# A change to a kernel

A Trainium2 kernel in raw Bass. Each change is traced through the code before it is run; then its result is given, and at the end why.

## The inputs

From the reference program:

~~~python
D_MODEL = 1024
BATCH = 1
SEQ = 256
DEPTH = 2
CHUNK = 64
Q_BLOCK = 128
N_MEM = 256
H_A = 4
DQK_A = 64
DV_A = 2 * DQK_A
H_B = 4
DH_B = 64
LEFT_CHUNKS = 8
REL_MAX = 128
H_C = 4
DH_C = 64
H_IDX = 8
D_IDX = 64
TOPK_MAX = 256
D_MIX = H_A * DV_A + H_B * DH_B + H_C * DH_C
SPLITS = (H_A * 2 * DQK_A, H_A * 2 * DQK_A, H_A * DV_A,
          H_B * DH_B, H_B * DH_B, H_B * DH_B,
          H_C * DH_C, H_C * DH_C, H_C * DH_C,
          H_IDX * D_IDX, D_IDX, H_IDX)
N_IN = sum(SPLITS)
H_X = 4
DH_X = D_MODEL // H_X
D_FF = 2816
N_EXPERTS = 8
TOP_K = 2
D_FF_E = 3584
ALPHA = (2.0 * DEPTH) ** 0.25
BETA = (8.0 * DEPTH) ** -0.25
LN_EPS = 1e-5
RMS_EPS = 1e-6
NEG_INF = -1e30
kernel_name = "hybrid_chunk_causal_diff_band_dsa_moe_encoder"
_drawn_inputs = setup_inputs
def setup_inputs(seed: int = 0) -> dict:
    key = jax.random.key(seed)
    ks = jax.random.split(key, 27)
    def nrm(k, shape, scale):
        return jax.random.normal(k, shape, jnp.float32) * scale
    n_dense = (DEPTH + 1) // 2
    n_moe = DEPTH // 2
    return {
        'x': nrm(ks[0], (BATCH, SEQ, D_MODEL), 1.0),
        'mem': nrm(ks[1], (BATCH, N_MEM, D_MODEL), 1.0),
        'w_in': nrm(ks[2], (DEPTH, D_MODEL, N_IN), D_MODEL ** -0.5),
        'lam_q1': nrm(ks[3], (DEPTH, DQK_A), 0.1),
        'lam_k1': nrm(ks[4], (DEPTH, DQK_A), 0.1),
        'lam_q2': nrm(ks[5], (DEPTH, DQK_A), 0.1),
        'lam_k2': nrm(ks[6], (DEPTH, DQK_A), 0.1),
        'diff_norm_g': 1.0 + nrm(ks[7], (DEPTH, DV_A), 0.02),
        'rel_bias': nrm(ks[8], (DEPTH, H_B, 2 * REL_MAX + 1), 0.1),
        'w_out': nrm(ks[9], (DEPTH, D_MIX, D_MODEL), D_MIX ** -0.5 * BETA),
        'ln1_g': 1.0 + nrm(ks[10], (DEPTH, D_MODEL), 0.02),
        'ln1_b': nrm(ks[11], (DEPTH, D_MODEL), 0.02),
        'xattn_wq': nrm(ks[12], (DEPTH, D_MODEL, D_MODEL), D_MODEL ** -0.5),
        'xattn_wk': nrm(ks[13], (DEPTH, D_MODEL, D_MODEL), D_MODEL ** -0.5),
        'xattn_wv': nrm(ks[14], (DEPTH, D_MODEL, D_MODEL), D_MODEL ** -0.5),
        'xattn_wo': nrm(ks[15], (DEPTH, D_MODEL, D_MODEL), D_MODEL ** -0.5 * BETA),
        'ln2_g': 1.0 + nrm(ks[16], (DEPTH, D_MODEL), 0.02),
        'ln2_b': nrm(ks[17], (DEPTH, D_MODEL), 0.02),
        'ffn_w1': nrm(ks[18], (n_dense, D_MODEL, D_FF), D_MODEL ** -0.5),
        'ffn_w3': nrm(ks[19], (n_dense, D_MODEL, D_FF), D_MODEL ** -0.5),
        'ffn_w2': nrm(ks[20], (n_dense, D_FF, D_MODEL), D_FF ** -0.5 * BETA),
        'moe_router': nrm(ks[21], (n_moe, D_MODEL, N_EXPERTS), D_MODEL ** -0.5),
        'moe_w1': nrm(ks[22], (n_moe, N_EXPERTS, D_MODEL, D_FF_E), D_MODEL ** -0.5),
        'moe_w3': nrm(ks[23], (n_moe, N_EXPERTS, D_MODEL, D_FF_E), D_MODEL ** -0.5),
        'moe_w2': nrm(ks[24], (n_moe, N_EXPERTS, D_FF_E, D_MODEL), D_FF_E ** -0.5 * BETA),
        'ln3_g': 1.0 + nrm(ks[25], (DEPTH, D_MODEL), 0.02),
        'ln3_b': nrm(ks[26], (DEPTH, D_MODEL), 0.02),
    }
def setup_inputs(seed=0):
    import zlib
    import numpy as np
    out = dict(_drawn_inputs(seed))
    spreads = {}
    factors = {'diff_norm_g': 5.533, 'rel_bias': 7.602}
    for name, (base, spread) in spreads.items():
        noise = np.random.default_rng([zlib.crc32(name.encode()), seed]).standard_normal(out[name].shape)
        drawn = base * np.exp(spread * noise) if base else spread * noise
        out[name] = __import__('jax').numpy.asarray(drawn.astype(out[name].dtype))
    for name, factor in factors.items():
        out[name] = (out[name] * factor).astype(out[name].dtype)
    return out
~~~

## The kernel

This version passes the check below. Parts that the changes do not touch are left out, as marked.

~~~python
import math
from contextlib import ExitStack
import numpy as np
import concourse.bass as bass
from concourse import mybir
P = 128
F32 = mybir.dt.float32
F32R = mybir.dt.float32r
BF16 = mybir.dt.bfloat16
I32 = mybir.dt.int32
ALU = mybir.AluOpType
ACT = mybir.ActivationFunctionType
# ... lines 13 to 22 left out
LN_EPS, RMS_EPS = 1e-5, 1e-6
# ... lines 24 to 28 left out
class Signal:
    def __init__(self, sem, per_layer, step=1):
        self.sem, self.per_layer, self.step = sem, per_layer, step
    def wait(self, eng, layer, count):
        eng.wait_ge(self.sem, layer * (self.per_layer * self.step) + count * self.step)
def after(eng, sem, count):
    eng.wait_ge(sem, count + 1)
class Order:
    def __init__(self, eng, sem):
        self.eng, self.sem, self.base, self.n = eng, sem, 0, 0
    def link(self, ins):
        self.n += 1
        ins.then_inc(self.sem, 1)
        self.eng.wait_ge(self.sem, self.base + self.n)
PLAN = [
    ("tile", "HT0", "a"), ("tile", "HT1", "v"), ("tile", "HT2", "a"), ("tile", "HT3", "v"),
    ("tile", "KI", "v"), ("tile", "QI0", "a"), ("tile", "QI1", "a"),
# ... lines 46 to 55 left out
    ("scores", "B1"), ("scores", "C1"), ("max", "B1"), ("max", "C1"), ("exp", "B1"), ("exp", "C1"),
    ("tile", "VA1", "a"), ("tile", "OA0", "v"), ("tile", "OA1", "v"),
    ("tile", "KX0", "a"), ("tile", "TB0", "a"), ("tile", "TC0", "v"),
# ... lines 59 to 66 stand in the diff
    ("tile", "VX0", "a"), ("over", 0), ("tile", "VX1", "a"), ("over", 1),
# ... lines 68 to 74 stand in the diff
TILES = [(x[1], x[2]) for x in PLAN if x[0] == "tile"]
TILE_AT = {name: i for i, (name, _) in enumerate(TILES)}
LAST = {name: "v" if who == "s" else who for name, who in TILES}
TAKEN = {w: [n for n, _ in TILES if LAST[n] == w] for w in "av"}
PARTED = [n for n, who in TILES if who == "s" or n[:2] in ("HT", "HX", "HF")]
GROUPS = [x[1] for x in PLAN if x[0] == "scores"]
PIECES = [x[1] if x[0] == "tile" else f"{x[1]}{x[2]}" for x in PLAN
          if x[0] == "acc" or x[0] == "tile" and x[1][0] in "QKV"]
PIECE_AT = {name: i for i, name in enumerate(PIECES)}
PIECE = 2048
SLOTS = 3
def through(group):
    return GROUPS.index("C0" if group == "B0" else group) + 1
def hybrid_encoder(nc, x, mem, w_in, lam_q1, lam_k1, lam_q2, lam_k2, diff_norm_g, rel_bias, w_out,
                   ln1_g, ln1_b, xattn_wq, xattn_wk, xattn_wv, xattn_wo, ln2_g, ln2_b,
                   ffn_w1, ffn_w3, ffn_w2, moe_router, moe_w1, moe_w3, moe_w2, ln3_g, ln3_b, out):
    _, SEQ, D = x.shape
    N_MEM = mem.shape[1]
    DEPTH = w_in.shape[0]
    N_IN = w_in.shape[2]
    D_FF = ffn_w1.shape[2]
    N_EXPERTS, D_FF_E = moe_w1.shape[1], moe_w1.shape[3]
    KT = D // P
    TB = SEQ // P
    ALPHA = (2.0 * DEPTH) ** 0.25
    assert (SEQ, N_MEM, D, TB, KT, DEPTH) == (256, 256, 1024, 2, 8, 2)
    HALF = D // 2
# ... lines 102 to 116 left out
    PAIRS = D_FF // (2 * P)
    assert PAIRS % 2 == 1 and PAIRS * 2 * P == D_FF
    FIRST = [0, len(PIECES) + 3 * PAIRS]
    ALL = FIRST[1] + len(PIECES)
    EXTRA = (2 * SEQ - 1) // (P + 1)
    assert EXTRA == 3 and TB == 2
    with ExitStack() as ctx:
        def sb(name, shape, dt=F32):
            return ctx.enter_context(nc.sbuf_tensor(name, shape, dt))
        def sem(name):
            return ctx.enter_context(nc.semaphore(name))
# ... lines 128 to 130 left out
        for name, n in (("RAW", SLOTS * PIECE), ("SPH", SLOTS * PIECE), ("SPL", SLOTS * PIECE),
                        ("QK", M_ALL * SEQ), ("VN", TB * D), ("KX", KT * N_MEM), ("VX", TB * D),
                        ("XTH", KT * SEQ), ("XTL", KT * SEQ), ("YMH", KT * N_MEM), ("YML", KT * N_MEM),
                        ("E", 3072), ("PT", 3072), ("H", TB * D)):
# ... lines 135 to 144 left out
        H = over("H", [P, TB, D])
# ... lines 146 to 171 left out
        st = sb("st", [P, TB, 2, 6])
        mv = sb("mv", [P, TB, 2])
        var = sb("var", [P, TB])
# ... lines 175 to 179 left out
        sums = sb("sums", [P, 8, 8])
# ... lines 181 to 235 left out
        S2H = {"a": over("S2ah", [P, PIECE], F32R, "H")[:], "b": over("S2bh", [P, PIECE], F32R, "E", PIECE)[:]}
# ... lines 237 to 258 left out
        before = sb("before", [P, P])
# ... lines 260 to 311 left out
        turned_lo = Signal(sem("turned_lo"), 12)
# ... lines 313 to 321 left out
        sum_done = Signal(sem("sum_done"), 12)
        var_ready = Signal(sem("var_ready"), 8)
        rstd_ready = Signal(sem("rstd_ready"), 8)
        norm_done = Signal(sem("norm_done"), 6)
        resid_done = Signal(sem("resid_done"), 3)
        ffn_g = sem("ffn_g")
        ffn_silu = sem("ffn_silu")
        ffn_u = sem("ffn_u")
        ffn_hidden = sem("ffn_hidden")
# ... lines 331 to 336 stand in the diff
        hi1, hi3 = by_place("hi1"), by_place("hi3")
        lo1, lo3 = by_place("lo1"), by_place("lo3")
# ... lines 339 to 372 left out
        def used(eng, g):
            layer = g >= FIRST[1]
            i = g - FIRST[layer]
            if i >= len(PIECES):
                p, part = (i - len(PIECES) + 1) // 3, (i - len(PIECES) + 1) % 3
                if i == FIRST[1] - 1:
                    eng.wait_ge(ffn_down, PAIRS)
                elif i == len(PIECES):
                    eng.wait_ge(ffn_g, 1)
                elif i == len(PIECES) + 1:
                    eng.wait_ge(ffn_u, 1)
                elif part == 0:
                    eng.wait_ge(ffn_g, p + 1)
                elif part == 1:
                    eng.wait_ge(ffn_down, p)
# ... lines 388 to 396 left out
        def is_small(g):
            return g in FIRST
# ... lines 399 to 405 left out
        def _(sp):
            for b in range(TB):
                sp.dma_start(N[:, b, :], x[0, b * P:(b + 1) * P, :]).then_inc(s_x, 16)
            def load(slot, dst, src):
                sp.dma_start(dst, src).then_inc(raw_loaded[slot], 16)
            def layer_pieces(layer):
                where = {"QI": (w_in, C_QI), "QA": (w_in, C_QA), "KA": (w_in, C_KA), "QB": (w_in, C_QB),
                         "KB": (w_in, C_KB), "VB": (w_in, C_VB), "QC": (w_in, C_QC), "KC": (w_in, C_KC),
                         "VC": (w_in, C_VC), "VA": (w_in, C_VA), "KX": (xattn_wk, 0), "VX": (xattn_wv, 0),
                         "WO": (w_out, 0), "QX": (xattn_wq, 0), "WX": (xattn_wo, 0)}
                for i, name in enumerate(PIECES):
                    g = FIRST[layer] + i
                    if g >= SLOTS:
                        sp.wait_ge(lo_done, g - SLOTS + 1)
                    if name == "KI":
# ... lines 421 to 425 left out
            def feed_forward():
                def piece(slot, w, k, held):
                    sp.wait_ge(lo_done, held)
                    dst = RAW[:, slot * PIECE:(slot + 1) * PIECE]
                    if w is ffn_w2:
                        load(slot, by_rows(dst), w[0][k, :].rearrange("(f p) n -> p f n", p=P))
                    else:
                        load(slot, by_tiles(dst), w[0][:, k].rearrange("(t p) n -> p t n", p=P))
                g = len(PIECES)
                piece(g % SLOTS, ffn_w1, slice(0, 2 * P), g - 2)
                piece((g + 1) % SLOTS, ffn_w3, slice(0, 2 * P), g - 1)
                with sp.Fori(1, PAIRS) as p:
                    now, one_before = bass.ds(p * (2 * P), 2 * P), bass.ds((p - 1) * (2 * P), 2 * P)
                    piece((g + 2) % SLOTS, ffn_w1, now, p * 3 + (g - 3))
                    piece((g + 3) % SLOTS, ffn_w2, one_before, p * 3 + (g - 2))
                    piece((g + 4) % SLOTS, ffn_w3, now, p * 3 + (g - 1))
                g = FIRST[1] - 1
                piece(g % SLOTS, ffn_w2, slice(D_FF - 2 * P, D_FF), g - 2)
# ... lines 444 to 446 left out
            def expert_weights(e, n):
                def up(c, j):
                    col = bass.ds(j * (2 * FE) + (0 if c == "a" else FE), FE)
                    after(sp, lo1[c], n * STEPS + j)
                    sp.dma_start(by_tiles(flat["R1" + c][:]), moe_w1[0, e][:, col].rearrange("(t p) n -> p t n", p=P)
                                 ).then_inc(loaded1[c], 16)
                    after(sp, lo3[c], n * STEPS + j)
                    sp.dma_start(by_tiles(flat["R3" + c][:]), moe_w3[0, e][:, col].rearrange("(t p) n -> p t n", p=P)
                                 ).then_inc(loaded3[c], 16)
# ... lines 456 to 460 left out
                up("a", 0)
                with sp.Fori(0, STEPS - 1) as j:
                    up("b", j)
                    down("a", j)
                    up("a", j + 1)
                    down("b", j)
                up("b", STEPS - 1)
# ... lines 468 to 471 left out
            sp.wait_ge(lo_done, ALL)
# ... lines 473 to 477 left out
            for b in range(TB):
                sp.dma_start(out[0, b * P:(b + 1) * P, :], H[:, b, :]).then_inc(s_out, 16)
            sp.wait_ge(s_out, 16 * TB)
        @block.gpsimd
        def _(pool):
# ... lines 483 to 489 left out
            for i, (gg, bb) in enumerate([(ln3_g, ln3_b), (ln1_g, ln1_b), (ln2_g, ln2_b)]):
                r = i * 2 * KT
                first, layers = (KT, 1) if i == 0 else (0, DEPTH)
                for rows, src in ((rows_g, gg), (rows_b, bb)):
                    pool.dma_start(rows[r + first:r + 2 * KT, :],
# ... lines 495 to 535 left out
            def to_rstd(n, layer, v, out_, width):
                var_ready.wait(pool, layer, n)
                g.tensor_tensor(out_, v, mhalf[:, 0:width], ALU.pow).then_inc(rstd_ready.sem, 1)
            for layer in range(DEPTH):
# ... lines 540 to 544 left out
                for i, (gg, bb) in enumerate(lns):
# ... lines 546 to 551 left out
                    for b in range(TB):
                        to_rstd(3 + 2 * i + b, layer, var[:, b:b + 1], rstd[:, b:b + 1], 1)
        @block.tensor
        def _(pe):
# ... lines 556 to 587 left out
            def parts(g):
                pe.wait_ge(lo_done, g + 1)
                return cut(SPH, g), cut(SPL, g)
# ... lines 591 to 605 stand in the diff
                    r = slice(b * P, (b + 1) * P)
                    for t in range(KT):
                        last = mm3(bank[:, SEQ + b * 8:SEQ + b * 8 + 8], XTH[:, t, r], XTL[:, t, r],
                                   WH[:, t, P:P + 8], WL[:, t, P:P + 8], t == 0, t == KT - 1)
                ready(last)
            def project_turned(name, g, XH, XL, layer):
                bank = begin(name, layer)
                WH, WL = [by_tiles(w) for w in parts(g)]
# ... lines 614 to 619 stand in the diff
            def rows_product(dsts, g, XH, XL):
                WH, WL = [by_tiles(w) for w in parts(g)]
# ... lines 622 to 631 left out
            def accumulate(name, layer):
# ... lines 633 to 642 left out
                for last in rows_product(dsts, FIRST[layer] + PIECE_AT[name], XTH, XTL):
                    last.then_inc(acc_ready.sem, 1)
            def group_free(group, layer):
# ... lines 646 to 655 left out
                else:
                    sum_done.wait(pe, layer, 4)
            def made(ins):
                ins.then_inc(scores_ready.sem, 1)
            def index_dots(b, layer):
                if b == 1:
                    for name in ("KI", "QI0", "QI1"):
                        taken(name, layer)
                    sum_done.wait(pe, layer, 0)
# ... lines 665 to 716 left out
            def scores_x(b, layer):
                if b == 0:
                    for name in ("QX2", "QX3", "KX3"):
# ... lines 720 to 777 left out
                    last = turn(bank[:, m * P:(m + 1) * P], N[:, b, (off + m) * P:(off + m + 1) * P])
                ready(last)
# ... lines 780 to 790 stand in the diff
                elif kind == "KX":
                    project_turned(name, g, YMH, YML, layer)
# ... lines 793 to 811 left out
            def body(layer):
                pe.wait_ge(ffn_hidden, layer * PAIRS)
                for step in PLAN:
                    kind, name = step[0], step[1]
# ... lines 816 to 818 left out
                        index_dots(name, layer)
                    elif kind == "scores":
# ... lines 821 to 837 stand in the diff
                def down(slot, split, made_, first=False, final=False):
                    pe.wait_ge(lo_done, split)
# ... lines 840 to 855 stand in the diff
                down((g + 3) % SLOTS, g + 4, 1, first=True)
                pe.wait_ge(ffn_hidden, 1)
                up((g + 4) % SLOTS, g + 5, 5, ffn_u)
                with pe.Fori(2, PAIRS) as p:
                    pe.wait_ge(ffn_silu, p)
                    up((g + 2) % SLOTS, p * 3 + g, 4, ffn_g)
                    down((g + 3) % SLOTS, p * 3 + (g + 1), p)
                    pe.wait_ge(ffn_hidden, p)
                    up((g + 4) % SLOTS, p * 3 + (g + 2), 5, ffn_u)
                g = FIRST[1] - 1
                down(g % SLOTS, g + 1, PAIRS, final=True)
            def mixture():
                pe.wait_ge(router_lo, 1)
# ... lines 869 to 874 stand in the diff
                pe.wait_ge(chosen_done, 1)
                mm(PS[:, 5, 0:8], before[:], chosen[:, 0, :], start=True, stop=True)
# ... lines 877 to 901 left out
                def up(c, which, k):
                    after(pe, (lo1 if which == 0 else lo3)[c], k + 1)
                    if which == 0:
                        after(pe, silu_done[c], k)
                    else:
                        after(pe, hidden_done[c], k)
                    WH, WL = (S1H, S1L) if which == 0 else (S3H, S3L)
                    WH, WL = by_tiles(WH[c]), by_tiles(WL[c])
                    bank = 2 + 2 * which + (c == "b")
                    for t in range(KT):
                        last = mm3(PS[:, bank, 0:FE], XGH[:, t, :], XGL[:, t, :], WH[:, t, :], WL[:, t, :],
                                   t == 0, t == KT - 1)
                    last.then_inc((g_ready if which == 0 else u_ready)[c], 1)
# ... lines 915 to 920 left out
                def down(c, k, first=False, final=False):
# ... lines 922 to 924 left out
                    for f in range(2):
                        r = slice(f * P, (f + 1) * P)
                        for half in range(2):
                            q = slice(half * HALF, (half + 1) * HALF)
                            last = mm3(PS[:, half, :], HTH[c][:, r], HTL[c][:, r], WH[:, f, q], WL[:, f, q],
                                       first and f == 0, final and f == 1)
                    last.then_inc(w2_used[c], 1)
                def start(n):
                    pe.wait_ge(gather_hi, n + 1)
                    pe.wait_ge(gather_lo, n + 1)
                    up("a", 0, n * STEPS)
                def item(n, ahead):
                    k0 = n * STEPS
                    up("a", 1, k0)
                    up("b", 0, k0)
# ... lines 940 to 945 left out
                    up("b", 1, k0)
                    pe.wait_ge(gatedT_done, n + 1)
                    down("a", k0, first=True)
                    with pe.Fori(1, STEPS) as j:
                        k = k0 + j
                        up("a", 0, k)
                        turn_hidden("b", k - 1)
                        up("a", 1, k)
                        down("b", k - 1)
                        up("b", 0, k)
                        turn_hidden("a", k)
                        up("b", 1, k)
# ... lines 958 to 964 left out
                    down("b", k, final=True)
# ... lines 966 to 969 left out
                    for i, bank in enumerate((7, 0, 1, 6)):
                        half, b = i // 2, i % 2
                        mm(PS[:, bank, :], GATEDT[:, b * P:(b + 1) * P],
                           YE[:, half * HALF:(half + 1) * HALF], start=True, stop=True
# ... lines 974 to 976 left out
                for c in "ab":
                    for signal in (g_ready, u_ready, turned_ready):
                        pe.sem_inc(signal[c], 1)
# ... lines 980 to 1025 left out
        NORM_ROW = {"HT": 0, "HX": 2, "HF": 4}
# ... lines 1027 to 1043 left out
        def _(act):
# ... lines 1045 to 1047 left out
            def split(g):
                act.wait_ge(raw_loaded[g % SLOTS], 16 * (g // SLOTS + 1))
                if g >= SLOTS:
                    used(act, g - SLOTS)
                if is_small(g):
                    for dst, src in zip(small_places(SPH, g), small_raw(g)):
                        last = high(dst, src)
                else:
                    last = high(cut(SPH, g), cut(RAW, g))
                last.then_inc(hi_done, 1)
            act.wait_ge(mem_ready, 1)
            for i in range(KT // 2):
                last = high(YMH[:, 2 * i:2 * i + 2, :].rearrange("p m t -> p (m t)"), PS[:, 1 + i, :])
# ... lines 1061 to 1067 stand in the diff
            act.wait_ge(columns_done, 3)
            act.wait_ge(dist_done, 1)
            act.wait_ge(s_table_out, 16)
# ... lines 1071 to 1105 left out
            def exps(group, layer):
                i = GROUPS.index(group)
                max_done.wait(act, layer, max(through(group), i + 1))
                for m in range(maps_of(group)):
                    last = a.activation(EV[group][:, m, :], score(group, m), ACT.Exp, bias=nmx[:, i, m:m + 1],
                                        scale=SCALE_X if group[0] == "X" else SCALE,
                                        accum_out=sums[:, i, m:m + 1])
                last.then_inc(exp_done.sem, 1)
# ... lines 1114 to 1122 stand in the diff
                        elif step[2] == "a":
                            take(name, layer)
                        elif step[2] == "s":
                            take_high(name, layer)
                    elif kind == "dots":
                        dots_ready.wait(act, layer, 2 - name)
# ... lines 1129 to 1140 stand in the diff
                    act.wait_ge(held, uses)
                    r = slice(slot * PIECE, (slot + 1) * PIECE)
                    high(SPH[:, r], RAW[:, r]).then_inc(hi_done, 1)
                def silu(p):
                    act.wait_ge(ffn_g, p + 1)
                    act.wait_ge(ffn_hidden, p)
                    a.activation(FSIL, PS[:, 4, :], ACT.Silu).then_inc(ffn_silu, 1)
                def split_hidden(p):
                    act.wait_ge(ffn_hidden, p + 1)
# ... lines 1150 to 1155 stand in the diff
                split(g + 4)
                assert (g + 2) // SLOTS == (g + 3) // SLOTS == (g + 4) // SLOTS - 1
                first = 16 * ((g + 2) // SLOTS + 1)
                with act.Fori(1, PAIRS - 1) as p:
                    silu(p)
                    split_ring((g + 2) % SLOTS, p * 16 + first, ffn_g, p + 1)
                    split_ring((g + 3) % SLOTS, p * 16 + first, ffn_down, p)
                    split_hidden(p)
                    split_ring((g + 4) % SLOTS, p * 16 + (first + 16), ffn_u, p + 1)
                silu(PAIRS - 1)
                split(FIRST[1] - 1)
# ... lines 1167 to 1173 stand in the diff
                resid_done.wait(act, 1, 2)
                for b in range(TB):
                    last = high(HRH[:, b, :], H[:, b, :])
# ... lines 1177 to 1204 left out
                def item(n, ahead):
                    k0 = n * STEPS
                    def step(c, k, last_turned, following, gates=False):
# ... lines 1208 to 1216 left out
                    step("a", k0, None, ("b", k0))
                    step("b", k0, ("a", k0), ("a", k0 + 1), gates=True)
                    with act.Fori(1, STEPS - 1) as j:
                        step("a", k0 + j, ("b", k0 + j - 1), ("b", k0 + j))
                        step("b", k0 + j, ("a", k0 + j), ("a", k0 + j + 1))
                    k = k0 + (STEPS - 1)
                    step("a", k, ("b", k - 1), ("b", k))
# ... lines 1224 to 1233 left out
                    a.activation(YE[:, 0:HALF], PS[:, 0, :], ACT.Copy).then_inc(y_act, 1)
# ... lines 1235 to 1253 left out
        def _(dve):
# ... lines 1255 to 1261 left out
            v.tensor_scalar(tail[:, P:2 * P], maskI[t8, 0:P], PT[t8, 2 * P + R - 1:2 * P + R], None,
                            ALU.add).then_inc(tail_done, 1)
# ... lines 1264 to 1276 left out
            for i in range(2):
                o.link(v.tensor_tensor(sq[:, i, :].rearrange("p (l d) -> p l d", l=DEPTH), lq[:, 2 * i],
                                       lq[:, 2 * i + 1], ALU.mult))
                last = v.tensor_reduce(lsum[:, i, :], sq[:, i, :].rearrange("p (l d) -> p l d", l=DEPTH),
                                       AX, ALU.add)
            last.then_inc(lam_ready, 1)
            dve.wait_ge(lam_exp, 1)
            for l in range(DEPTH):
                o.link(v.tensor_tensor(neglam[:, l:l + 1], lexp[:, 1, l:l + 1], lexp[:, 0, l:l + 1], ALU.subtract))
                o.link(v.tensor_scalar(neglam[:, l:l + 1], neglam[:, l:l + 1], -lam_inits[l], None, ALU.add))
            def low(dst, src, hi):
                return v.tensor_tensor(dst, src, hi, ALU.subtract)
            def split(g):
                dve.wait_ge(hi_done, g + 1)
                if is_small(g):
                    for dst, src, hi in zip(small_places(SPL, g), small_raw(g), small_places(SPH, g)):
                        last = low(dst, src, hi)
                else:
                    last = low(cut(SPL, g), cut(RAW, g), cut(SPH, g))
                last.then_inc(lo_done, 1)
            dve.wait_ge(mem_hi, 1)
            for i in range(KT // 2):
                m = slice(2 * i, 2 * i + 2)
# ... lines 1300 to 1306 stand in the diff
            dve.wait_ge(s_x, 16 * TB)
            for b in range(TB):
                o.link(v.tensor_copy(H[:, b, :], N[:, b, :]))
            setup_links = o.n
            def turned(kind, layer):
                def affine(k):
                    name = f"{kind}{k}"
                    tile_ready.wait(dve, layer, TILE_AT[name] + 1)
                    for t in range(2):
                        last = v.tensor_scalar(TURN[k][:, t * SEQ:(t + 1) * SEQ],
                                               tile_bank(name)[:, t * SEQ:(t + 1) * SEQ],
                                               column(LG, NORM_ROW[kind], layer, 2 * k + t),
                                               column(LB, NORM_ROW[kind], layer, 2 * k + t), ALU.mult, ALU.add)
                    last.then_inc(tile_taken["v"].sem, 1)
                def split_rows(k):
# ... lines 1322 to 1324 left out
                    low(lo, TURN[k], hi).then_inc(turned_lo.sem, 1)
# ... lines 1326 to 1331 left out
            def take(name, layer):
                tile_ready.wait(dve, layer, TILE_AT[name] + 1)
                bank = tile_bank(name)
                if name == "KI":
# ... lines 1336 to 1351 left out
            def select(b, part, layer):
                n = NKEYS[b]
                score, rest = isc[:, 0:n], work[:, 0:n]
                if part == 0:
                    relu_done.wait(dve, layer, 2 - b)
                    tile_taken["v"].wait(dve, layer, TAKEN["v"].index("KI") + 1)
                    selected.wait(dve, layer, b)
                    for h in range(H_IDX):
                        o.link(v.scalar_tensor_tensor(out=score, in0=DOT[b][:, place(h, H_IDX), :],
                                                      scalar=WI[:, b, h:h + 1],
                                                      in1=maskI[:, 2 * P - n:] if h == 0 else score,
                                                      op0=ALU.mult, op1=ALU.add))
# ... lines 1364 to 1382 left out
            def inverse_sums(group, layer):
# ... lines 1384 to 1386 left out
                o.link(v.reciprocal(rs[:, i, 0:n], sums[:, i, 0:n]))
                return i
            def mix_maps(b, layer):
# ... lines 1390 to 1392 left out
                o.link(v.scalar_tensor_tensor(out=mix[:], in0=pair(sums, 0), scalar=neglam[:, bass.ds(layer, 1)],
                                              in1=pair(rs, 1), op0=ALU.mult, op1=ALU.mult))
                for h in range(H_A):
                    e0, e1 = EV[group][:, h, :], EV[group][:, H_A + h, :]
                    last = v.scalar_tensor_tensor(out=e0, in0=e1, scalar=mix[:, h:h + 1], in1=e0,
                                                  op0=ALU.mult, op1=ALU.add)
                last.then_inc(probs_ready.sem, 1)
            def rows_a(b, layer):
# ... lines 1401 to 1409 left out
                o.link(v.tensor_reduce(ss[:], sq, AX, ALU.add))
                v.tensor_scalar(ss[:], ss[:], 1.0 / DV_A, RMS_EPS, ALU.mult, ALU.add).then_inc(var_ready.sem, 1)
# ... lines 1412 to 1414 left out
            def rows_bc(b, layer):
# ... lines 1416 to 1419 left out
                for g, c in (("B", 0), ("C", 256)):
# ... lines 1421 to 1424 left out
                                           ALU.mult)
                    if g == "B":
# ... lines 1427 to 1437 stand in the diff
                                ).then_inc(norm_done.sem, 1)
            def residual_sum(half, b, first, layer):
                z = H[:, b, half * HALF:(half + 1) * HALF]
                v.scalar_tensor_tensor(out=z, in0=z, scalar=ALPHA, in1=PS[:, 2 * half + b, :], op0=ALU.mult,
                                       op1=ALU.add).then_inc(sum_done.sem, 1)
            def residual_rows(o, which, layer):
                norm_done.wait(dve, layer, 2 * which + 2)
                gb_loaded.wait(dve, layer, which + 1)
                for b in range(TB):
                    o.link(v.tensor_tensor(H[:, b, :], N[:, b, :], GB[:, 0, :], ALU.mult))
# ... lines 1448 to 1462 stand in the diff
                group = f"X{b}"
                i = inverse_sums(group, layer)
                r = rs[:, i, 0:4].rearrange("p (h u) -> p h u", u=1).to_broadcast([P, 4, N_MEM])
                v.tensor_tensor(EV[group], EV[group], r, ALU.mult).then_inc(probs_ready.sem, 1)
# ... lines 1467 to 1475 stand in the diff
                        elif name[:2] == "OA":
                            rows_a(int(name[2]), layer)
# ... lines 1478 to 1480 left out
                        elif step[2] == "v":
                            take(name, layer)
                        elif step[2] == "s":
                            take_low(name, layer)
                    elif kind == "select":
                        select(name, step[2], layer)
                    elif kind == "max":
                        maxima(name, layer)
                    elif kind == "mix":
# ... lines 1490 to 1507 stand in the diff
                    dve.wait_ge(hi_done, made_)
                    r = slice(slot * PIECE, (slot + 1) * PIECE)
                    low(SPL[:, r], RAW[:, r], SPH[:, r]).then_inc(lo_done, 1)
                def hidden(p):
# ... lines 1512 to 1514 left out
                    v.tensor_tensor(FHID, FSIL, PS[:, 5, :], ALU.mult).then_inc(ffn_hidden, 1)
                    dve.wait_ge(ffn_hi, p + 1)
# ... lines 1517 to 1522 stand in the diff
                with dve.Fori(1, PAIRS - 1) as p:
                    split_ring((g + 2) % SLOTS, p * 3 + (g + 3))
                    split_ring((g + 3) % SLOTS, p * 3 + (g + 4))
                    hidden(p)
                    split_ring((g + 4) % SLOTS, p * 3 + (g + 5))
                split(FIRST[1] - 1)
# ... lines 1529 to 1544 stand in the diff
                EIGHT = slice(0, N_EXPERTS)
                o.link(v.memset(logit[:], FILL))
                o.link(v.memset(take1[:], FILL))
# ... lines 1548 to 1563 left out
                o.link(v.tensor_scalar(gw[:, :, 2:3], gw[:, :, 1:2], 1.0, None, ALU.add))
                o.link(v.reciprocal(gw[:, :, 2:3], gw[:, :, 2:3]))
                o.link(v.tensor_tensor(gw[:, :, 3:4], gw[:, :, 1:2], gw[:, :, 2:3], ALU.mult))
                for b in range(TB):
                    o.link(v.tensor_tensor(gate[:, b, :], chosen[:, b, :], gtmp[:, b, :], ALU.subtract))
                    o.link(v.tensor_scalar(gtmp[:, b, :], gtmp[:, b, :], gw[:, b, 2:3], None, ALU.mult))
                    o.link(v.scalar_tensor_tensor(out=gate[:, b, :], in0=gate[:, b, :], scalar=gw[:, b, 3:4],
                                                  in1=gtmp[:, b, :], op0=ALU.mult, op1=ALU.add))
# ... lines 1572 to 1574 left out
                o.link(v.tensor_reduce(full[:, 3:4], ctmp[:], AX, ALU.add))
                o.link(v.tensor_scalar(ctmp[:], ctmp[:], -64.0, 64.0, ALU.mult, ALU.add))
                o.link(v.tensor_tensor(cand[:], ctmp[:], iota_s[0:1, EIGHT], ALU.add))
                for j in range(EXTRA):
                    o.link(v.tensor_reduce(full[:, j:j + 1], cand[:], AX, ALU.min))
                    o.link(v.tensor_scalar(ctmp[:], cand[:], full[:, j:j + 1], 64.0, ALU.is_equal, ALU.mult))
                    o.link(v.tensor_tensor(cand[:], cand[:], ctmp[:], ALU.add))
                o.link(v.tensor_scalar(full[:, 0:EXTRA], full[:, 0:EXTRA], float(N_EXPERTS - 1), None, ALU.min))
                v.tensor_copy(fulli[:], full[:]).then_inc(table_done, 1)
                norm_done.wait(dve, DEPTH - 1, 4)
                for b in range(TB):
                    o.link(v.tensor_scalar(N[:, b, :], H[:, b, :], ALPHA, None, ALU.mult))
                dve.wait_ge(rows_hi, 1)
                for b in range(TB):
                    last = low(HRL[:, b, :], H[:, b, :], HRH[:, b, :])
                last.then_inc(rows_lo, 1)
                for c in "ab":
                    for signal in (lo1, lo3, hidden_done, turned_done):
                        dve.sem_inc(signal[c], 1)
# ... lines 1594 to 1626 left out
                def item(e, n, ahead):
                    def step(c, k, last_turned, following):
# ... lines 1629 to 1635 left out
                    step("a", k0, None, ("b", k0))
                    step("b", k0, ("a", k0), ("a", k0 + 1))
                    if ahead:
                        onehots(e + 1, n + 1, 0)
                    with dve.Fori(1, STEPS - 1) as j:
                        step("a", k0 + j, ("b", k0 + j - 1), ("b", k0 + j))
                        step("b", k0 + j, ("a", k0 + j), ("a", k0 + j + 1))
                    k = k0 + (STEPS - 1)
                    step("a", k, ("b", k - 1), ("b", k))
# ... lines 1645 to 1653 left out
                    v.tensor_copy(YE[:, HALF:D], PS[:, 1, :]).then_inc(y_dve, 1)
# ... lines 1655 to 1657 left out
                    for i, bank in enumerate((7, 0, 1, 6)):
                        half, b = i // 2, i % 2
                        z = N[:, b, half * HALF:(half + 1) * HALF]
                        dve.wait_ge(scatter_ready, n * 4 + (i + 1))
                        v.tensor_tensor(z, z, PS[:, bank, :], ALU.add).then_inc(scatter_done, 1)
# ... lines 1663 to 1678 left out
                for b in range(TB):
                    statistics(o, N, b, layer)
# ... lines 1681 to 1710 left out
~~~

## The check

Each version is built for the chip and then run in the instruction-level simulator with its race detector on. The run must end, and the outputs must be finite and agree with the reference within bounds. A version can fail by a data race, a semaphore race, a deadlock, NaN or inf, wrong values, a read of memory that it has not written, or a refusal by the build. The simulator fills memory that was never written with NaN and refuses most reads of bytes that still belong to an earlier tile.

## Change 1, to the kernel above

~~~diff
--- before.py
+++ after.py
@@ -59,8 +59,8 @@
     ("tile", "KX1", "a"), ("tile", "TB1", "a"), ("tile", "TB2", "v"), ("tile", "TC1", "a"), ("tile", "TC2", "v"),
     ("tile", "OBC0", "v"), ("tile", "OBC1", "v"),
     ("tile", "YA0", "s"), ("tile", "YB0", "s"), ("tile", "YA1", "s"), ("tile", "YB1", "s"),
-    ("acc", "WO", 0), ("acc", "WO", 1), ("acc", "WO", 2), ("acc", "WO", 3), ("sums", 0),
-    ("tile", "KX2", "a"), ("tile", "KX3", "a"), ("norm", 0),
+    ("acc", "WO", 0), ("acc", "WO", 1), ("acc", "WO", 2), ("acc", "WO", 3), ("norm", 0),
+    ("tile", "KX2", "a"), ("tile", "KX3", "a"),
     ("tile", "HX0", "a"), ("tile", "HX1", "v"), ("tile", "HX2", "a"), ("tile", "HX3", "v"),
     ("tile", "QX0", "a"), ("tile", "QX1", "a"), ("residual", 0), ("tile", "QX2", "a"), ("tile", "QX3", "a"),
     ("scores", "X0"), ("scores", "X1"), ("max", "X0"), ("max", "X1"), ("exp", "X0"), ("exp", "X1"),
@@ -68,7 +68,7 @@
     ("tile", "TX0", "a"), ("tile", "TX1", "v"), ("tile", "VX2", "a"), ("tile", "TX2", "a"), ("tile", "TX3", "v"),
     ("tile", "VX3", "a"),
     ("tile", "OX0", "s"), ("tile", "OX1", "s"), ("tile", "OX2", "s"), ("tile", "OX3", "s"),
-    ("acc", "WX", 0), ("acc", "WX", 1), ("acc", "WX", 2), ("acc", "WX", 3), ("sums", 1), ("norm", 1),
+    ("acc", "WX", 0), ("acc", "WX", 1), ("acc", "WX", 2), ("acc", "WX", 3), ("norm", 1),
     ("tile", "HF0", "a"), ("tile", "HF1", "v"), ("tile", "HF2", "a"), ("tile", "HF3", "v"),
     ("residual", 1),
 ]
@@ -331,6 +331,7 @@
         ffn_hi = sem("ffn_hi")
         ffn_lo = sem("ffn_lo")
         ffn_down = sem("ffn_down")
+        ffn_first_rows = sem("ffn_first_rows")
         def by_place(name):
             return {c: sem(f"{name}_{c}") for c in "ab"}
         loaded1, loaded3, loaded2 = by_place("loaded1"), by_place("loaded3"), by_place("loaded2")
@@ -591,15 +592,21 @@
             def turned_rows(name, layer):
                 bank = begin(name, layer)
                 k = int(name[2])
-                for t in (2 * k, 2 * k + 1):
-                    for b in range(TB):
+                for b in range(TB):
+                    if k == 0:
+                        norm_done.wait(pe, layer, {"HT": 0, "HX": 2, "HF": 4}[name[:2]] + (b + 1 if name[:2] != "HT" else 0))
+                    for t in (2 * k, 2 * k + 1):
                         c = (t % 2) * SEQ + b * P
                         last = turn(bank[:, c:c + P], N[:, b, t * P:(t + 1) * P])
                 ready(last)
+            def fresh(count, t, layer):
+                if t % 2 == 0:
+                    turned_lo.wait(pe, layer, count + t // 2 + 1)
             def project_small(g, layer):
                 bank = begin("KI", layer)
                 WH, WL = [w[:, 0:KT * (P + 8)].rearrange("p (t n) -> p t n", t=KT) for w in parts(g)]
                 for t in range(KT):
+                    fresh(0, t, layer)
                     mm3(bank[:, 0:SEQ], WH[:, t, 0:P], WL[:, t, 0:P], XTH[:, t, :], XTL[:, t, :],
                         t == 0, t == KT - 1)
                 for b in range(TB):
@@ -614,6 +621,8 @@
                 for m in range(2):
                     c = slice(m * P, (m + 1) * P)
                     for t in range(KT):
+                        if name == "QX0" and m == 0:
+                            fresh(4, t, layer)
                         last = mm3(bank[:, m * SEQ:(m + 1) * SEQ], WH[:, t, c], WL[:, t, c], XH[:, t, :], XL[:, t, :],
                                    t == 0, t == KT - 1)
                 ready(last)
@@ -780,11 +789,7 @@
             def tile(name, layer):
                 kind, i = name[:2], int(name[-1]) if name[-1].isdigit() else 0
                 g = FIRST[layer] + PIECE_AT[name] if name in PIECE_AT else None
-                if name in ("KI", "QX0"):
-                    turned_lo.wait(pe, layer, 4 if name == "KI" else 8)
                 if kind in ("HT", "HX", "HF"):
-                    if i == 0:
-                        norm_done.wait(pe, layer, {"HT": 0, "HX": 2, "HF": 4}[kind])
                     turned_rows(name, layer)
                 elif name == "KI":
                     project_small(g, layer)
@@ -821,17 +826,18 @@
                         {"A": scores_a, "B": scores_b, "C": scores_c, "X": scores_x}[name[0]](int(name[1]), layer)
                     elif kind == "acc":
                         accumulate(f"{name}{step[2]}", layer)
-                turned_lo.wait(pe, layer, 12)
                 sum_done.wait(pe, layer, 8)
             def feed_forward():
                 FIRST_FFN = len(PIECES)
-                def up(slot, split, bank, signal):
+                def up(slot, split, bank, signal, first=False):
                     pe.wait_ge(lo_done, split)
                     r = slice(slot * PIECE, (slot + 1) * PIECE)
                     WH, WL = by_tiles(SPH[:, r]), by_tiles(SPL[:, r])
                     for m in range(2):
                         c = slice(m * P, (m + 1) * P)
                         for t in range(KT):
+                            if first and m == 0:
+                                fresh(8, t, 0)
                             last = mm3(PS[:, bank, m * SEQ:(m + 1) * SEQ], WH[:, t, c], WL[:, t, c],
                                        XTH[:, t, :], XTL[:, t, :], t == 0, t == KT - 1)
                     last.then_inc(signal, 1)
@@ -840,16 +846,18 @@
                     pe.wait_ge(ffn_lo, made_)
                     r = slice(slot * PIECE, (slot + 1) * PIECE)
                     WH, WL = by_rows(SPH[:, r]), by_rows(SPL[:, r])
-                    for f in range(2):
-                        for b in range(TB):
+                    for b in range(TB):
+                        for f in range(2):
                             for half in range(2):
                                 c = slice(half * HALF, (half + 1) * HALF)
                                 q = slice(b * P, (b + 1) * P)
                                 last = mm3(PS[:, 2 * half + b, :], FHH[:, f, q], FHL[:, f, q], WH[:, f, c],
                                            WL[:, f, c], first and f == 0, final and f == 1)
+                        if final and b == 0:
+                            last.then_inc(ffn_first_rows, 1)
                     last.then_inc(ffn_down, 1)
                 g = FIRST_FFN
-                up(g % SLOTS, g + 1, 4, ffn_g)
+                up(g % SLOTS, g + 1, 4, ffn_g, first=True)
                 up((g + 1) % SLOTS, g + 2, 5, ffn_u)
                 pe.wait_ge(ffn_silu, 1)
                 up((g + 2) % SLOTS, g + 3, 4, ffn_g)
@@ -869,6 +877,8 @@
                 for b in range(TB):
                     r = slice(b * P, (b + 1) * P)
                     for t in range(KT):
+                        if b == 0:
+                            fresh(8, t, 1)
                         last = mm3(PS[:, 4, b * 8:b * 8 + 8], XTH[:, t, r], XTL[:, t, r],
                                    routerh[:, t, :], routerl[:, t, :], t == 0, t == KT - 1)
                 last.then_inc(router_ready, 1)
@@ -1061,7 +1071,7 @@
             last.then_inc(mem_hi, 1)
             act.wait_ge(lam_ready, 1)
             a.activation(lam_work[:, 2 * DEPTH:4 * DEPTH], lam_work[:, 0:2 * DEPTH], ACT.Exp).then_inc(lam_exp, 1)
-            for g in range(SLOTS):
+            for g in range(SLOTS - 1):
                 split(g)
             act.wait_ge(s_router, 16)
             high(routerh[:], router[:]).then_inc(router_hi, 1)
@@ -1114,9 +1124,12 @@
             def body(layer):
                 for step in PLAN:
                     kind, name = step[0], step[1]
-                    piece = None
+                    piece = f"{name}{step[2]}" if kind == "acc" else name
+                    if piece in PIECE_AT:
+                        g = FIRST[layer] + PIECE_AT[piece] + SLOTS - 1
+                        if g < ALL:
+                            split(g)
                     if kind == "tile":
-                        piece = name
                         if name[:2] in NORM_ROW:
                             if name[2] == "0":
                                 turned(name[:2], layer)
@@ -1129,12 +1142,6 @@
                         a.activation(DOT[name], DOTS[name], ACT.Relu).then_inc(relu_done.sem, 1)
                     elif kind == "exp":
                         exps(name, layer)
-                    elif kind == "acc":
-                        piece = f"{name}{step[2]}"
-                    if piece in PIECE_AT:
-                        g = FIRST[layer] + PIECE_AT[piece] + SLOTS
-                        if g < ALL:
-                            split(g)
             def feed_forward():
                 def split_ring(slot, loads, held, uses):
                     act.wait_ge(raw_loaded[slot], loads)
@@ -1150,6 +1157,7 @@
                     act.wait_ge(ffn_down, p)
                     high(FHH[:].rearrange("p f t -> p (f t)"), FHID).then_inc(ffn_hi, 1)
                 g = len(PIECES)
+                split(g + 2)
                 silu(0)
                 split(g + 3)
                 split_hidden(0)
@@ -1167,7 +1175,6 @@
                 split(FIRST[1])
                 split_hidden(PAIRS - 1)
                 split(FIRST[1] + 1)
-                split(FIRST[1] + 2)
             def mixture():
                 act.wait_ge(logit_done, 1)
                 a.activation(gw[:, :, 1:2], gw[:, :, 0:1], ACT.Exp).then_inc(exp2_done, 1)
@@ -1300,7 +1307,7 @@
                 last = low(YML[:, m, :].rearrange("p m t -> p (m t)"), PS[:, 1 + i, :],
                            YMH[:, m, :].rearrange("p m t -> p (m t)"))
             last.then_inc(mem_done, 1)
-            for g in range(SLOTS):
+            for g in range(SLOTS - 1):
                 split(g)
             dve.wait_ge(router_hi, 1)
             low(routerl[:], router[:], routerh[:]).then_inc(router_lo, 1)
@@ -1427,11 +1434,15 @@
                         o.link(last)
                 last.then_inc(tile_taken["v"].sem, 1)
                 tile_taken["v"].wait(dve, layer, TAKEN["v"].index(name) + 1)
+            def half_statistics(o, z, b, half):
+                o.link(v.bn_stats(st[:, b, half, :], z[:, b, half * HALF:(half + 1) * HALF]))
+            def variance(o, b):
+                o.link(v.bn_aggr(mv[:, b, :], st[:, b].rearrange("p c s -> p (c s)")))
+                v.tensor_scalar(var[:, b:b + 1], mv[:, b, 1:2], LN_EPS, None, ALU.add).then_inc(var_ready.sem, 1)
             def statistics(o, z, b, layer):
                 for half in range(2):
-                    o.link(v.bn_stats(st[:, b, half, :], z[:, b, half * HALF:(half + 1) * HALF]))
-                o.link(v.bn_aggr(mv[:, b, :], st[:, b].rearrange("p c s -> p (c s)")))
-                v.tensor_scalar(var[:, b:b + 1], mv[:, b, 1:2], LN_EPS, None, ALU.add).then_inc(var_ready.sem, 1)
+                    half_statistics(o, z, b, half)
+                variance(o, b)
             def normalise(z, b, which, layer):
                 rstd_ready.wait(dve, layer, 3 + 2 * which + b)
                 v.tensor_scalar(N[:, b, :], z[:, b, :], mv[:, b, 0:1], rstd[:, b:b + 1], ALU.subtract, ALU.mult
@@ -1448,15 +1459,15 @@
                 o.link(v.tensor_tensor(H[:, 0, :], H[:, 0, :], GB[:, 1, :], ALU.add))
                 v.tensor_tensor(H[:, 1, :], H[:, 1, :], GB[:, 1, :], ALU.add).then_inc(resid_done.sem, 1)
                 resid_done.wait(dve, layer, which + 1)
-            def sublayer_sums(which, layer):
+            def sublayer_norm(which, layer):
                 for half in range(2):
                     for b in range(TB):
                         acc_ready.wait(dve, layer, 8 * which + 4 * half + 2 + b + 1)
                         residual_sum(half, b, 4 * which, layer)
-            def sublayer_norm(which, layer):
-                sum_done.wait(dve, layer, 4 * which + 4)
-                for b in range(TB):
-                    statistics(o, H, b, layer)
+                        sum_done.wait(dve, layer, 4 * which + 2 * half + b + 1)
+                        half_statistics(o, H, b, half)
+                        if half == 1:
+                            variance(o, b)
                 for b in range(TB):
                     normalise(H, b, which, layer)
             def normalise_probs(b, layer):
@@ -1467,9 +1478,12 @@
             def body(layer):
                 for step in PLAN:
                     kind, name = step[0], step[1]
-                    piece = None
+                    piece = f"{name}{step[2]}" if kind == "acc" else name
+                    if piece in PIECE_AT:
+                        g = FIRST[layer] + PIECE_AT[piece] + SLOTS - 1
+                        if g < ALL:
+                            split(g)
                     if kind == "tile":
-                        piece = name
                         if name[:2] in NORM_ROW:
                             if name[2] == "0":
                                 turned(name[:2], layer)
@@ -1490,18 +1504,10 @@
                         mix_maps(name, layer)
                     elif kind == "over":
                         normalise_probs(name, layer)
-                    elif kind == "sums":
-                        sublayer_sums(name, layer)
                     elif kind == "norm":
                         sublayer_norm(name, layer)
                     elif kind == "residual":
                         residual_rows(o, name, layer)
-                    elif kind == "acc":
-                        piece = f"{name}{step[2]}"
-                    if piece in PIECE_AT:
-                        g = FIRST[layer] + PIECE_AT[piece] + SLOTS
-                        if g < ALL:
-                            split(g)
             def feed_forward(layer):
                 o = Order(dve, order_ffn)
                 def split_ring(slot, made_):
@@ -1517,6 +1523,7 @@
                     low(FHL[:].rearrange("p f t -> p (f t)"), FHID, FHH[:].rearrange("p f t -> p (f t)")
                         ).then_inc(ffn_lo, 1)
                 g = len(PIECES)
+                split(g + 2)
                 split(g + 3)
                 hidden(0)
                 split(g + 4)
@@ -1529,16 +1536,18 @@
                 split(FIRST[1])
                 hidden(PAIRS - 1)
                 split(FIRST[1] + 1)
-                dve.wait_ge(ffn_down, PAIRS)
-                for half in range(2):
-                    for b in range(TB):
+                for b in range(TB):
+                    if b == 0:
+                        dve.wait_ge(ffn_first_rows, 1)
+                    else:
+                        dve.wait_ge(ffn_down, PAIRS)
+                    for half in range(2):
                         residual_sum(half, b, 8, layer)
-                sum_done.wait(dve, layer, 12)
-                for b in range(TB):
-                    statistics(o, H, b, layer)
+                        sum_done.wait(dve, layer, 8 + 2 * b + half + 1)
+                        half_statistics(o, H, b, half)
+                    variance(o, b)
                 for b in range(TB):
                     normalise(H, b, 2, layer)
-                split(FIRST[1] + 2)
                 residual_rows(o, 2, layer)
             def mixture(layer):
                 o = Order(dve, order_moe)
~~~

### Trace

1. The diff, hunk by hunk.
- PLAN: the `("sums", 0/1)` steps go, and `("norm", 0)` moves ahead of KX2 and KX3. PIECES keeps its order.
- New semaphore `ffn_first_rows`.
- PE `turned_rows`: b becomes the outer loop, with a `norm_done` wait per b when k == 0.
- PE `fresh`: per-pair `turned_lo` waits in `project_small`, QX0, the first FFN `up` and the router. The whole waits in `tile` and `body` go.
- PE `down`: b outside f, with an increment of `ffn_first_rows` after the rows of b = 0 in the final call.
- ACT and DVE: two setup splits instead of three; the body splits piece i+2 before its step instead of i+3 after it. `split(g + 2)` opens the FFN and `split(FIRST[1] + 2)` leaves its end.
- DVE: `statistics` is divided into `half_statistics` and `variance`; `sublayer_norm` takes in the sums; the FFN tail goes row block by row block.

2. Split numbering. Setup makes 0 and 1. Piece i in layer 0 makes i+2, so KI (0) makes 2, QI0 makes 3, and the last piece, L-1 with L = len(PIECES), makes L+1. Then `split(g + 2)` with g = L makes L+2, followed by the old L+3 and L+4. At the tail FIRST[1] and FIRST[1]+1 are made; KI of layer 1 makes FIRST[1]+2. In layer 1 WX1 makes ALL-1, and `if g < ALL` stops the rest. Every index occurs once, in order, on both engines, so the absolute `hi_done` and `lo_done` thresholds, such as `p * 3 + (g + 3)`, still fit.

3. Can the later splits form a cycle? ACT at piece i waits through `used` for piece i-1 (slot (i+2)%3 = (i-1)%3). PE needs `lo_done` i+1 for piece i, which was made at plan position i-2. So PE can finish i-1 without anything that ACT does at i. SP loads i+2 after `lo_done` i. At the FFN start, PE's `up(g)` and `up(g+1)` need `lo_done` g+1 and g+2, made at WX2 and WX3; `split(g + 2)` needs only piece g-1 used, ahead of `silu(0)`. No cycle shows; the end of `used` is left out.

4. `norm_done`. It is `Signal(sem("norm_done"), 6)`, and `wait` asks for `layer * 6 + count`. Its increment is in `normalise`: `v.tensor_scalar(N[:, b, :], ...).then_inc(norm_done.sem, 1)`, one per b. The printed calls are `sublayer_norm(0)` with 2, `sublayer_norm(1)` with 2 and the FFN tail with 2, which is 6 per layer and equals the constant. Nothing is left over for a hidden increment in layer 0: HT of layer 1 waits for 6, and `residual_rows` waits for `2 * which + 2`, which is 2 after norm 0 and 4 after norm 1.

5. The old wait for HX0 was count 2, which is the value after norm 0, and for HF0 count 4, the value after norm 1. These numbers are end counts, not start counts. The new line is `{"HT": 0, "HX": 2, "HF": 4}[name[:2]] + (b + 1 if name[:2] != "HT" else 0)`. By hand in layer 0:
- HT0: b = 0 asks 0, b = 1 asks 0; both pass.
- HX0: b = 0 asks 2 + 1 = 3, b = 1 asks 4.
- HF0: b = 0 asks 5, b = 1 asks 6.
After `sublayer_norm(0)` the semaphore holds 2. Is there something that brings the third increment before HX0 runs?

6. The third increment belongs to `normalise(H, 0, 1, 0)` in `sublayer_norm(1)`. That call first waits on `acc_ready.wait(dve, layer, 8 * 1 + ...)`, increments of the WX accumulations on PE. In the plan WX stands far behind HX0 on PE, and PE issues its stream in program order: its sequencer stands at the `wait_ge` for 3. DVE meanwhile goes to the HX tiles and waits on `tile_ready` for HX1, and ACT on HX0. No other engine can raise `norm_done`. So PE, ACT and DVE stop in layer 0, on every schedule. The Trainium skill's hang page names just this, an unsatisfiable set of semaphore waits, as a usual cause of a kernel hang.

7. Does anything earlier fail first? In the HT tiles only the order of the four transposes per bank changes; the `c` offsets stay at 0, 128, 256 and 384. `fresh(0, t, layer)` asks `turned_lo` 1 at t = 0, 2 at t = 2, 3 at t = 4 and 4 at t = 6. Each `split_rows(k)` gives one increment with `low(lo, TURN[k], hi).then_inc(turned_lo.sem, 1)`, which writes the columns 2k and 2k+1 that PE reads next. The b loop of the small part comes after t = 6 and so has all four. This closes for KI.

8. The new `sublayer_norm(0)`: `residual_sum(half, b, ...)` increments `sum_done`, then the wait asks 1, 2, 3, 4 for (0,0), (0,1), (1,0), (1,1), matching `2*half + b + 1`. `half_statistics` reads that half of H after its write has completed. `variance` for b follows its second half and gives `var_ready`; b = 0 precedes b = 1, as Pool expects with `3 + 2 * i + b`. `o.link` orders the statistics before `bn_aggr`, whose own `o.link` precedes the `tensor_scalar`. `normalise` waits for `rstd_ready`. No new operand is of an unusual kind. DVE's norm does not wait for KX2 or KX3, so the plan move is not a cycle.

9. The rest lies behind the hang. `fresh(4, ...)` and `fresh(8, ...)` ask 5 to 8 and 9 to 12, which fits 12 per layer. `down` keeps `start` on f == 0 and stop on f == 1 for each of its four banks 2*half + b, so b outside f opens no second group in a bank. `ffn_first_rows` is raised once, by the last matmul of b = 0 (banks 0 and 2), and the FFN tail reads just those. Its `sum_done` values are 9 to 12.

10. Weighing: the splits, the `fresh` waits and the regrouped sums close. The wait in `turned_rows` for HX0 is one normalisation too far, asking 3 where 2 is all that can arrive, and nothing earlier on the printed lines fails. The forecast is a hang in layer 0, before the cross attention queries.

Verdict before the run: it deadlocks (chance of passing: 3 in 100).

### Result

The version deadlocked.

~~~text
DeadlockException: Deadlock detected!
simulate(): machine quiescent with 55 timeline(s) still parked — deadlock:
  core 0 I-149: parked on SemWait { wait: SyncWait { sync_type: semaphore, id: 127, ant_name: Some("lo_done"), wait_mode: sem_ge_imm, wait_value: Some(26), wait_reg: None }, receive_overhead_ns: 0 }
  core 0 I-2293: parked on SemWait { wait: SyncWait { sync_type: semaphore, id: 148, ant_name: Some("norm_done"), wait_mode: sem_ge_imm, wait_value: Some(3), wait_reg: None }, receive_overhead_ns: 29 }
~~~

## Trying a fix

Steps 5 and 6 found this fault: `norm_done` at 3 is the HX0 wait for b = 0 in `turned_rows`, while norm 0 brings 2. The parked `lo_done` 26 is likely a downstream load wait. The dictionary must hold start counts; HF has the same slip.

~~~diff
--- before.py
+++ after.py
@@ -595,5 +595,5 @@
                 for b in range(TB):
                     if k == 0:
-                        norm_done.wait(pe, layer, {"HT": 0, "HX": 2, "HF": 4}[name[:2]] + (b + 1 if name[:2] != "HT" else 0))
+                        norm_done.wait(pe, layer, {"HT": 0, "HX": 0, "HF": 2}[name[:2]] + (b + 1 if name[:2] != "HT" else 0))
                     for t in (2 * k, 2 * k + 1):
                         c = (t % 2) * SEQ + b * P
~~~

HX0 now asks for 1 and 2, HF0 for 3 and 4, so each row block waits for exactly its own `normalise`, and HT keeps the full count of the layer before. The new risk is what the hang hid: the finer `turned_lo` waits, the shifted splits against the left-out part of `used`, and the row-wise FFN tail. Their printed counts close, so a pass is likely. Chance of passing: 86 in 100.

The patched version passed the check.

The run confirms the cure in the simulator: HX0 asks 1 and 2, HF0 asks 3 and 4. The patched version was not run on a chip. It keeps the wait per row block for HX and HF and gives up nothing of the change. HT0 still asks the whole count at b = 0, as the change wrote it. The finer `turned_lo` waits, the shifted splits and the row-wise FFN tail passed together; no run tested one alone.

## Why change 1 failed

The deciding rule comes from the code's own signal counts: a wait for one member of a group must ask for at least the count before the group plus that member's place, and for no more than can arrive while the wait stands; `normalise` increments `norm_done` once per b. Before the change, the end counts 2 and 4 stood alone in a single wait ahead of HX0 and HF0, so nothing was added to them. A chip would hang too, since its semaphore would not reach 3 either; not run.

The trace in hindsight. The forecast was right, and steps 5 and 6 decided it. Step 4's six increments agree with the constant 6 for layer 0, the layer that runs the FFN tail, and step 2's split numbering recounts as written. Step 3 rested partly on the left-out end of `used`. The patched version, whose split lines are unchanged, settles that doubt in the simulator, as it does for the `fresh` waits and the regrouped sums of steps 7 to 9. The trace named no second fault. The parked `lo_done` wait was not forecast separately; it likely follows from the same stop.

To carry over. When one wait for a finished group is split into a wait per member, check whether the old constant was the count at the group's end or at its start, and compare each new threshold with the increment of the member that it guards and with the increments that can arrive while the wait stands.
